# A change to a kernel

A Trainium2 kernel in Tile. Each change is traced through the code before it is run; then its result is given, and at the end why.

## The inputs

From the reference program:

~~~python
D_MODEL = 1024
BATCH = 1
SEQ = 512
DEPTH = 1
POOL_WIDTH = D_MODEL // 2
POOL_GROUPS = 4
POOL_GROUP_WIDTH = POOL_WIDTH // POOL_GROUPS
POOL_WINDOWS = (2, 4, 8, 16)
CONV_WIDTH = D_MODEL // 2
CONV_KERNEL = 31
N_BRANCHES = 2
IN_WIDTH = POOL_WIDTH + 2 * CONV_WIDTH + N_BRANCHES * D_MODEL
PEER_HEADS = 8
PEER_KEY_DIM = 256
PEER_HALF_DIM = PEER_KEY_DIM // 2
N_KEYS = 128
N_EXPERTS = N_KEYS * N_KEYS
PEER_TOPK_HALF = 16
PEER_TOPK = 16
PEER_CHUNK = 128
N_MOD = 6
EPS = 1e-6
kernel_name = "hybrid_pool_conformer_peer_adaln"
_drawn_inputs = setup_inputs
def setup_inputs(seed: int = 0) -> dict:
    key = jax.random.key(seed)
    ks = jax.random.split(key, 24)
    def nrm(k, shape, scale):
        return jax.random.normal(k, shape, jnp.float32) * scale
    def gain(k, shape):
        return 1.0 + 0.05 * jax.random.normal(k, shape, jnp.float32)
    L = DEPTH
    return {
        "x": nrm(ks[0], (BATCH, SEQ, D_MODEL), 1.0),
        "c": nrm(ks[1], (BATCH, D_MODEL), 1.0),
        "ada_w": nrm(ks[2], (L, D_MODEL, N_MOD * D_MODEL), 0.5 * D_MODEL ** -0.5),
        "ada_b": nrm(ks[3], (L, N_MOD * D_MODEL), 0.01),
        "norm1_g": gain(ks[4], (L, D_MODEL)),
        "w_in": nrm(ks[5], (L, D_MODEL, IN_WIDTH), D_MODEL ** -0.5),
        "b_in": nrm(ks[6], (L, IN_WIDTH), 0.01),
        "pool_w": nrm(ks[7], (L, POOL_GROUPS, POOL_GROUP_WIDTH, POOL_GROUP_WIDTH), POOL_GROUP_WIDTH ** -0.5),
        "pool_scale": gain(ks[8], (L, POOL_WIDTH)),
        "pool_up": nrm(ks[9], (L, POOL_WIDTH, D_MODEL), POOL_WIDTH ** -0.5),
        "dw_kernel": nrm(ks[10], (L, CONV_KERNEL, CONV_WIDTH), CONV_KERNEL ** -0.5),
        "dw_bias": nrm(ks[11], (L, CONV_WIDTH), 0.01),
        "conv_ln_g": gain(ks[12], (L, CONV_WIDTH)),
        "conv_ln_b": nrm(ks[13], (L, CONV_WIDTH), 0.01),
        "conv_out": nrm(ks[14], (L, CONV_WIDTH, D_MODEL), CONV_WIDTH ** -0.5),
        "w_out": nrm(ks[15], (L, D_MODEL, D_MODEL), D_MODEL ** -0.5),
        "norm2_g": gain(ks[16], (L, D_MODEL)),
        "w_query": nrm(ks[17], (L, D_MODEL, PEER_HEADS * PEER_KEY_DIM), D_MODEL ** -0.5),
        "sub_keys_1": nrm(ks[18], (L, N_KEYS, PEER_HALF_DIM), PEER_HALF_DIM ** -0.5),
        "sub_keys_2": nrm(ks[19], (L, N_KEYS, PEER_HALF_DIM), PEER_HALF_DIM ** -0.5),
        "expert_u": nrm(ks[20], (L, N_EXPERTS, D_MODEL), D_MODEL ** -0.5),
        "expert_v": nrm(ks[21], (L, N_EXPERTS, D_MODEL), PEER_HEADS ** -0.5),
        "final_g": gain(ks[22], (D_MODEL,)),
    }
def setup_inputs(seed=0):
    import zlib
    import numpy as np
    out = dict(_drawn_inputs(seed))
    spreads = {}
    factors = {'ada_b': 5.793,
     'norm1_g': 4.995,
     'b_in': 32.221,
     'pool_scale': 6.507,
     'dw_bias': 53.14,
     'conv_ln_g': 48.409,
     'conv_ln_b': 64.0,
     'norm2_g': 22.096}
    for name, (base, spread) in spreads.items():
        noise = np.random.default_rng([zlib.crc32(name.encode()), seed]).standard_normal(out[name].shape)
        drawn = base * np.exp(spread * noise) if base else spread * noise
        out[name] = __import__('jax').numpy.asarray(drawn.astype(out[name].dtype))
    for name, factor in factors.items():
        out[name] = (out[name] * factor).astype(out[name].dtype)
    return out
~~~

## The kernel

This version passes the check below.

~~~python
from contextlib import ExitStack
import concourse.bass as bass
import concourse.tile as tile
from concourse import mybir
from concourse.masks import make_identity
F32 = mybir.dt.float32
F16 = mybir.dt.float16
I32 = mybir.dt.int32
U32 = mybir.dt.uint32
AF = mybir.ActivationFunctionType
OP = mybir.AluOpType
AX = mybir.AxisListType
PSUM = bass.MemoryType.PSUM
P = 128
T = 512
D = 1024
NDC = D // P
NH = 8
TOPK = 16
HK = NH * TOPK
NB = 128
NA = T - NB
NTILE = 128
KCONV = 31
EPS = 1e-6
WS = 256.0
IWS = 1.0 / WS
VS = 64.0
GS = 4096.0
TG = 8
TST = 16
NS = 49
LAG, SPEND, DB, HOLD, VX = 3, 1.1, 3, 4, 1
LASTN = 3
XL = 124
GF = 0
GB = 3
TV = 4
SW = 0.9
SWE = 15
WSP = 0.25
ADAB = 3
FU = 3
BUD = 3.9
PL = ()
LNO = (1, 2, 2, 3, 4, 5, 6)
NPC = 6
EO = 0
POOLU = ((1, 1), (1, 2), (1, 3), (1, 5), (1, 7))
XA = 1
UL = 6
PEU = ()
BU, BV = 2.9, 0.7
STAIR = [TOPK // (a + 1) for a in range(TOPK)]
NCAND = sum(STAIR)
STARTS = [sum(STAIR[:a]) for a in range(TOPK)]
COLS = {}
_n = 0
for _name, _w in (("c", 8), ("ada_b", 48), ("norm1_g", 8), ("norm2_g", 8), ("b_in", 28),
                  ("pool_scale", 4), ("dw_bias", 4), ("conv_ln_g", 4), ("conv_ln_b", 4),
                  ("dw_kernel", 4 * KCONV)):
    COLS[_name] = (_n, _w)
    _n += _w
NCOLS = _n
def body(tc, xt, cols, c_row, ada_n, ada_t, win, pool_w, pup, cvo, wout, wq, keys, ut, un, vn, fg, out, dbg=None):
    nc = tc.nc
    V, A, G, PE, SP = nc.vector, nc.scalar, nc.gpsimd, nc.tensor, nc.sync
    es = ExitStack()
    const = es.enter_context(tc.tile_pool(name="const", bufs=1))
    stream = es.enter_context(tc.tile_pool(name="stream", bufs=1))
    dram = es.enter_context(tc.tile_pool(name="dram", bufs=1, space=bass.MemoryType.DRAM))
    ps_s = es.enter_context(tc.tile_pool(name="ps_s", bufs=2, space=PSUM))
    es.enter_context(tc.manual_schedule())
    def dump(name, ap):
        if dbg is not None and name in dbg:
            SP.dma_start(dbg[name], ap)
    def bc_row(ap, n):
        return bass.AP(tensor=ap.tensor, offset=ap.offset, ap=[[0, P], [1, n]])
    colt = const.tile([P, NCOLS], F32, name="colt")
    SP.dma_start(colt, cols)
    def col(name):
        o, w = COLS[name]
        return colt[:, o:o + w]
    ident = const.tile([P, P], F32, name="ident")
    make_identity(nc, ident)
    identh = const.tile([P, P], F16, name="identh")
    V.tensor_copy(identh, ident)
    ones_d = const.tile([P, P], F32, name="ones_d")
    V.memset(ones_d, 1.0 / D)
    ones_c = const.tile([P, P], F32, name="ones_c")
    V.memset(ones_c, 1.0 / 512)
    eps = const.tile([P, 1], F32, name="eps")
    V.memset(eps, EPS)
    warm = const.tile([P, 1], F32, name="warm")
    keyt = const.tile([P, 2, P], F32, name="keyt")
    h2hi = const.tile([P, NDC, T], F16, name="h2hi")
    h2lo = const.tile([P, NDC, T], F16, name="h2lo")
    h2b = const.tile([P, D], F32, name="h2b")
    gate2 = const.tile([P, D], F32, name="gate2")
    x1d = dram.tile([T // P, P, D], F32, name="x1d")
    wd = dram.tile([NA // TST, P, P, TST], F32, name="wd")
    def load_unit(src, bufs=4, pool=None):
        f = (pool or stream).tile([P, 1024], F32, name="unit_f", tag="f32", bufs=bufs)
        SP.dma_start(f, src)
        return f
    def high(f, scale, bufs=4, pool=None):
        hi = (pool or stream).tile([P, 1024], F16, name="unit_hi", tag="hi", bufs=bufs)
        A.activation(hi, f, AF.Copy, scale=scale)
        return hi
    def low(f, hi, scale, bufs=4, pool=None, eng=None):
        lo = (pool or stream).tile([P, 1024], F16, name="unit_lo", tag="lo", bufs=bufs)
        if eng is None:
            V.scalar_tensor_tensor(lo, f, scale, hi, op0=OP.mult, op1=OP.subtract)
        else:
            A.activation(f, f, AF.Copy, scale=scale)
            eng.tensor_tensor(lo, f, hi, op=OP.subtract)
        return hi, lo
    order = [8, 4, 9, 5, 0, 10, 6, 1, 11, 7, 2, 20, 21, 22, 3] + [23 + j for j in range(5)] + [12 + j for j in range(8)]
    units = [win[j] for j in order] + [pup[j] for j in range(4)] + [cvo[j] for j in range(4)]
    units += [wout[j] for j in range(8)] + [wq[j] for j in range(16)] + [ut[j] for j in range(NTILE)]
    loaded, highs, halves, used = {}, {}, {}, [0]
    def run_ahead(n, nl=4, nh=3, ns=2):
        for j in range(n, min(n + nl, len(units))):
            if j not in loaded:
                loaded[j] = load_unit(units[j])
        for j in range(n, min(n + nh, len(units))):
            if j not in highs:
                highs[j] = high(loaded[j], WS)
        for j in range(n, min(n + ns, len(units))):
            if j not in halves:
                halves[j] = low(loaded[j], highs[j], WS, eng=G if j in PL else None)
    def next_unit():
        n = used[0]
        used[0] += 1
        run_ahead(n)
        return halves.pop(n)
    def lows_ahead():
        run_ahead(used[0], nl=0, nh=0, ns=2)
    fill = []
    def spend(us, width=1):
        k = 0
        while us > 0 and fill:
            g = fill[k % min(width, len(fill))]
            try:
                us -= next(g)
                k += 1
            except StopIteration:
                fill.remove(g)
        return us
    def mm3(o, a, b, start, stop):
        PE.matmul(o, a[0], b[0], start=start, stop=False)
        PE.matmul(o, a[0], b[1], start=False, stop=False)
        PE.matmul(o, a[1], b[0], start=False, stop=stop)
    xs_ = ExitStack()
    xp = xs_.enter_context(tc.tile_pool(name="xp", bufs=1, side="right"))
    x_t = xp.tile([P, NDC, T], F32, name="x_t")
    fs = ExitStack()
    front = fs.enter_context(tc.tile_pool(name="front", bufs=1))
    pfs = ExitStack()
    psf = pfs.enter_context(tc.tile_pool(name="psf", bufs=1, space=PSUM))
    def ps():
        return psf.tile([P, 512], F32, name="mm", tag="mm", bufs=4)
    def dense(rhs, p=None):
        hi, lo = next_unit()
        p = ps()
        for k in range(NDC):
            s = slice(k * P, (k + 1) * P)
            mm3(p, (hi[:, s], lo[:, s]), (rhs[0][:, k], rhs[1][:, k]), k == 0, k == NDC - 1)
        return p
    crow = front.tile([P, D], F32, name="crow")
    SP.dma_start(crow, bc_row(c_row, D))
    A.activation(crow, crow, AF.Silu)
    cact = front.tile([P, NDC], F32, name="cact")
    A.activation(cact, col("c"), AF.Silu)
    mods = [const.tile([P, NDC], F32, name=f"mod{b}") for b in range(6)]
    sig = front.tile([P, 16, T], F32, name="sig")
    def load_ada(u):
        f = front.tile([P, D], F32, name="ada_f", tag="ada_f", bufs=ADAB)
        SP.dma_start(f, ada_t[u - 2 * NDC])
        return f
    def modulate(k, acol, scol, r, hi, lo):
        if k < NDC:
            V.scalar_tensor_tensor(sig[:, k], x_t[:, k], acol[:, k:k + 1], r, op0=OP.mult, op1=OP.mult)
            A.activation(hi[:, k], sig[:, k], AF.Identity, bias=scol[:, k:k + 1])
        if k:
            V.scalar_tensor_tensor(lo[:, k - 1], sig[:, k - 1], scol[:, k - 1:k], hi[:, k - 1],
                                   op0=OP.add, op1=OP.subtract)
    def first_units(n, psum, rhs, per_chunk, finish):
        outs = [psum() for _ in range(n)]
        n0 = used[0]
        used[0] += n
        for k in range(NDC + n):
            per_chunk(k)
            for j in range(n):
                c = k - 1 - j
                if 0 <= c < NDC:
                    hi, lo = halves[n0 + j]
                    s = slice(c * P, (c + 1) * P)
                    mm3(outs[j], (hi[:, s], lo[:, s]), (rhs[0][:, c], rhs[1][:, c]), c == 0, c == NDC - 1)
                    if c == NDC - 1:
                        halves[n0 + j] = None
                        finish(j, outs[j])
    yc = front.tile([P, 4, T], F32, name="yc")
    hhi = front.tile([P, NDC, T], F16, name="hhi")
    hlo = front.tile([P, NDC, T], F16, name="hlo")
    shift1, a1 = mods[0], mods[1]
    early = {}
    def start_load(j):
        if j < NDC:
            for b in range(2):
                n = (2 * j + b) % 6
                f = sig[:, 8 + 2 * n:10 + 2 * n] if n < 4 else yc[:, 2 * n - 8:2 * n - 6]
                f = early[b, j] = f.rearrange("p a b -> p (a b)")
                SP.dma_start(f, ada_n[b * NDC + j])
    pn1 = psf.tile([P, 512], F32, name="ssq", tag="st", bufs=2)
    for j in range(XA):
        start_load(j)
    for k in range(NDC):
        SP.dma_start(x_t[:, k], xt[:, k])
        sq = front.tile([P, 512], F32, name="sq", tag="rstd" if k == 0 else "sql", bufs=1 if k == 0 else 4)
        A.activation(sq, x_t[:, k], AF.Square)
        if k == 0:
            sq0 = sq
        elif k < NDC - 1:
            V.tensor_tensor(sq0, sq0, sq, op=OP.add)
    PE.matmul(pn1, ones_d, sq0, start=True, stop=False)
    PE.matmul(pn1, ones_d, sq, start=False, stop=True)
    for j in range(XA, 3):
        start_load(j)
    rstd = front.tile([P, 512], F32, name="rstd")
    A.activation(rstd, pn1, AF.Sqrt, bias=eps)
    b1 = front.tile([P, NDC], F32, name="b1")
    V.scalar_tensor_tensor(b1, col("ada_b")[:, 8:16], 1.0, col("norm1_g"), op0=OP.add, op1=OP.mult)
    pmod = psf.tile([P, 512], F32, name="pmod", tag="st", bufs=2)
    def start_mod(k):
        for b in range(2):
            f = early.pop((b, k))
            if (b, k) in PEU:
                for c in range(NDC):
                    PE.matmul(pmod[:, 2 * k + b:2 * k + b + 1], f[:, c * P:(c + 1) * P], cact[:, c:c + 1],
                              start=(c == 0), stop=(c == NDC - 1))
                mcol[b, k] = pmod[:, 2 * k + b:2 * k + b + 1]
            elif (b, k) in POOLU:
                m = mcol[b, k] = mods[b][:, k:k + 1]
                G.tensor_tensor(f, f, crow, op=OP.mult)
                A.activation(f, f, AF.Copy, accum_out=m)
            else:
                m = mcol[b, k] = mods[b][:, k:k + 1]
                V.scalar_tensor_tensor(f, f, 1.0, crow, op0=OP.mult, op1=OP.mult, accum_out=m)
        start_load(k + 3)
    mcol = {}
    bin_ = col("b_in")
    dwk = front.tile([P, 4 * KCONV], F32, name="dwk")
    V.tensor_scalar(dwk, col("dw_kernel"), IWS, None, op0=OP.mult)
    bws = front.tile([P, 4], F32, name="bws")
    V.tensor_scalar(bws, bin_[:, 4:8], WS, None, op0=OP.mult)
    PADC = KCONV - 1
    pw = front.tile([P, 4, P], F32, name="pw")
    rec = front.tile([P, 4, 16], F32, name="rec")
    for q in range(4):
        for i in range(16):
            G.memset(rec[:, q, i:i + 1], 1.0 / min(i + 1, 2 << q))
    mxhi = front.tile([P, 4, T], F16, name="mxhi")
    mxlo = front.tile([P, 4, T], F16, name="mxlo")
    ychi = front.tile([P, 4, T], F16, name="ychi")
    yclo = front.tile([P, 4, T], F16, name="yclo")
    def conv(q, g):
        y = ps_s.tile([P, 512], F32, name="s_ps", tag="s_ps", bufs=2)
        V.tensor_scalar(y, g[:, 0:T], dwk[:, q * KCONV:q * KCONV + 1], col("dw_bias")[:, q:q + 1],
                        op0=OP.mult, op1=OP.add)
        yield 0.6
        for i in range(1, KCONV):
            V.scalar_tensor_tensor(y, g[:, i:i + T], dwk[:, q * KCONV + i:q * KCONV + i + 1], y,
                                   op0=OP.mult, op1=OP.add)
            yield 0.68
        A.activation(yc[:, q], y, AF.Copy)
    def windows(q, p):
        pt = front.tile([P, 16 + T], F32, name="pt", bufs=2)
        G.memset(pt[:, :16], 0.0)
        A.activation(pt[:, 16:], p, AF.Identity, scale=IWS, bias=bin_[:, q:q + 1])
        cur, step = pt, 1
        while step < (2 << q):
            nx = front.tile([P, 16 + T], F32, name="win%d" % step, tag="pwa" if step in (1, 4) else "pwb", bufs=1)
            if 4 * step <= (2 << q):
                G.memset(nx[:, :16], 0.0)
            G.tensor_tensor(nx[:, 16:], cur[:, 16:], cur[:, 16 - step:16 - step + T], op=OP.add)
            cur, step = nx, 2 * step
        return cur, pt
    def pooled(q, cur, pt):
        df = front.tile([P, T], F32, name="df", tag="df", bufs=2)
        V.scalar_tensor_tensor(df, cur[:, 16:], 0.5 / (1 << q), pt[:, 16:], op0=OP.mult, op1=OP.subtract)
        V.tensor_tensor(df[:, :16], cur[:, 16:32], rec[:, q], op=OP.mult)
        V.tensor_tensor(df[:, :16], df[:, :16], pt[:, 16:32], op=OP.subtract)
        return df
    def pool_map(q, df):
        pm = ps()
        PE.matmul(pm, pw[:, q], df, start=True, stop=True)
        A.activation(mxhi[:, q], pm, AF.Copy, scale=col("pool_scale")[:, q:q + 1])
        V.scalar_tensor_tensor(mxlo[:, q], pm, col("pool_scale")[:, q:q + 1], mxhi[:, q],
                               op0=OP.mult, op1=OP.subtract)
    nada = [2 * NDC]
    adaf = []
    def ada_load():
        if nada[0] < 6 * NDC:
            adaf.append((nada[0], load_ada(nada[0])))
            nada[0] += 1
    def ada_step():
        if adaf:
            u, f = adaf.pop(0)
            b, j = divmod(u, NDC)
            G.tensor_tensor(f, f, crow, op=OP.mult)
            A.activation(f, f, AF.Copy, accum_out=mods[b][:, j:j + 1])
            if j == NDC - 1:
                G.tensor_tensor(mods[b], mods[b], col("ada_b")[:, b * 8:(b + 1) * 8], op=OP.add)
    lnorm = {}
    def ln_mean():
        lnorm["mu"] = psf.tile([P, 512], F32, name="mu", tag="st", bufs=2)
        ys = front.tile([P, 512], F32, name="ys", tag="sql", bufs=4)
        G.tensor_tensor(ys, yc[:, 0], yc[:, 1], op=OP.add)
        G.tensor_tensor(ys, ys, yc[:, 2], op=OP.add)
        lnorm["ys"] = ys
    def ln_mean2():
        PE.matmul(lnorm["mu"], ones_c, lnorm["ys"], start=True, stop=False)
        PE.matmul(lnorm["mu"], ones_c, yc[:, 3], start=False, stop=True)
    def ln_center():
        for q in range(4):
            V.tensor_tensor(yc[:, q], yc[:, q], lnorm["mu"], op=OP.subtract)
        lnorm["sq"] = []
        for q in range(4):
            sq = front.tile([P, 512], F32, name="sql", tag="sql", bufs=4)
            A.activation(sq, yc[:, q], AF.Square)
            lnorm["sq"].append(sq)
            if q in (1, 2):
                G.tensor_tensor(lnorm["sq"][0], lnorm["sq"][0], sq, op=OP.add)
    def ln_var():
        pv = psf.tile([P, 512], F32, name="var", tag="st", bufs=2)
        PE.matmul(pv, ones_c, lnorm["sq"][0], start=True, stop=False)
        PE.matmul(pv, ones_c, lnorm["sq"][3], start=False, stop=True)
        lnorm["r"] = front.tile([P, 512], F32, name="rstdc", tag="rstd")
        A.activation(lnorm["r"], pv, AF.Sqrt, bias=eps)
    def ln_scale():
        V.reciprocal(lnorm["r"], lnorm["r"])
        for q in range(4):
            V.tensor_tensor(yc[:, q], yc[:, q], lnorm["r"], op=OP.mult)
    def ln_silu():
        run_ahead(used[0], nl=3, nh=3, ns=2)
        for q in range(4):
            A.activation(yc[:, q], yc[:, q], AF.Silu, scale=col("conv_ln_g")[:, q:q + 1],
                         bias=col("conv_ln_b")[:, q:q + 1])
            A.activation(ychi[:, q], yc[:, q], AF.Copy)
    def ln_low():
        for q in range(4):
            V.tensor_tensor(yclo[:, q], yc[:, q], ychi[:, q], op=OP.subtract)
    LN = (ln_mean, ln_mean2, ln_center, ln_var, ln_scale, ln_silu, ln_low)
    at = {}
    def after(n, f, *a):
        at.setdefault(n, []).append((f, a))
    gated, wins, dfs = {}, {}, {}
    def do_df(q):
        dfs[q] = pooled(q, *wins[q])
    def do_map(q):
        pool_map(q, dfs[q])
    def start_chunk(k):
        e = max(0, k - NDC) + FU - EO
        run_ahead(0, nl=min(k + 2, FU) if k < 6 else FU + 3, nh=min(k + 1, FU) if k < NDC else e, ns=min(k, FU) if k <= NDC else e)
        if k == 0:
            start_mod(0)
            start_mod(1)
            V.reciprocal(rstd, rstd)
        if k + 2 < NDC:
            start_mod(k + 2)
        if k < NDC:
            s = slice(k, k + 1)
            V.tensor_tensor(shift1[:, s], mcol[0, k], col("ada_b")[:, s], op=OP.add)
            V.scalar_tensor_tensor(a1[:, s], mcol[1, k], col("norm1_g")[:, s], b1[:, s], op0=OP.mult, op1=OP.add)
        if k <= NDC:
            modulate(k, a1, shift1, rstd, hhi, hlo)
        if k == 6:
            ada_load()
            SP.dma_start(pw, pool_w)
            SP.dma_start(keyt, keys)
    def unit_out(n, p):
        j = order[n]
        budget = BUD
        if 8 <= j < 12:
            sg = gated[j - 8] = front.tile([P, T], F32, name="sg", bufs=2)
            A.activation(sg, p, AF.Sigmoid, scale=IWS, bias=bin_[:, j:j + 1])
        elif 4 <= j < 8:
            g = front.tile([P, PADC + T], F32, name="glu", bufs=4)
            G.memset(g[:, :PADC], 0.0)
            V.scalar_tensor_tensor(g[:, PADC:], p, bws[:, j - 4:j - 3], gated[j - 4], op0=OP.add, op1=OP.mult)
            fill.append(conv(j - 4, g))
            budget -= 0.7
        elif j < 4:
            wins[j] = windows(j, p)
            after(n + 2, do_df, j)
            after(n + 4, do_map, j)
        else:
            A.activation(sig[:, j - 12], p, AF.Sigmoid, scale=IWS, bias=bin_[:, j:j + 1])
        if n >= FU:
            lows_ahead()
        for f, a in at.get(n, []):
            f(*a)
            budget -= 0.8
        ada_step()
        ada_load()
        spend(budget, 2)
        if not fill and n > 12 and "c" not in lnorm:
            lnorm["c"] = n
            for k, f in zip(LNO, LN):
                after(n + k, f)
    first_units(FU, ps, (hhi, hlo), start_chunk, unit_out)
    dump("hhi", hhi)
    for n in range(FU, len(order)):
        unit_out(n, dense((hhi, hlo)))
    nu = len(order)
    if fill:
        spend(1e9, 2)
        for f in LN:
            f()
    dump("yc", yc)
    def half(rhs):
        hi, lo = next_unit()
        r = []
        for jj in range(2):
            p = ps()
            for k in range(4):
                s = slice(k * 256 + jj * P, k * 256 + (jj + 1) * P)
                mm3(p, (hi[:, s], lo[:, s]), (rhs[0][:, k], rhs[1][:, k]), k == 0, k == 3)
            r.append(p)
        return r
    for u in range(4):
        for jj, p in enumerate(half((mxhi, mxlo))):
            j = 2 * u + jj
            V.scalar_tensor_tensor(sig[:, j], p, IWS, sig[:, j], op0=OP.mult, op1=OP.mult)
        lows_ahead()
        for f, a in at.get(nu + u, []):
            f(*a)
        ada_step()
        ada_load()
    mghi, mglo = hhi, hlo
    mg_lows = []
    def mg_low(j, m):
        V.tensor_tensor(mglo[:, j], m, mghi[:, j], op=OP.subtract)
    for u in range(4):
        for jj, p in enumerate(half((ychi, yclo))):
            j = 2 * u + jj
            m = front.tile([P, T], F32, name="m", tag="sql", bufs=4)
            V.scalar_tensor_tensor(m, p, IWS, sig[:, 8 + j], op0=OP.mult, op1=OP.mult)
            G.tensor_tensor(m, m, sig[:, j], op=OP.add)
            A.activation(mghi[:, j], m, AF.Copy)
            mg_lows.append((j, m))
            if len(mg_lows) > 1:
                mg_low(*mg_lows.pop(0))
        lows_ahead()
        ada_step()
        ada_load()
    mg_low(*mg_lows.pop(0))
    while adaf or nada[0] < 6 * NDC:
        ada_step()
        ada_load()
    gate1, shift2, a2 = mods[2], mods[3], mods[4]
    V.tensor_scalar(gate1, gate1, IWS, None, op0=OP.mult)
    V.scalar_tensor_tensor(a2, a2, 1.0, col("norm2_g"), op0=OP.add, op1=OP.mult)
    pn2 = psf.tile([P, 512], F32, name="ssq2", tag="st", bufs=2)
    sqs = {}
    A.activation(warm, eps, AF.Sqrt)
    for j in range(NDC):
        p = dense((mghi, mglo))
        V.scalar_tensor_tensor(x_t[:, j], p, gate1[:, j:j + 1], x_t[:, j], op0=OP.mult, op1=OP.add)
        sqs[j] = front.tile([P, 512], F32, name="sq2", tag="sql", bufs=4) if j else yc[:, 0]
        A.activation(sqs[j], x_t[:, j], AF.Square)
        lows_ahead()
        if 0 < j < NDC - 1:
            G.tensor_tensor(sqs[0], sqs[0], sqs[j], op=OP.add)
    PE.matmul(pn2, ones_d, sqs[0], start=True, stop=False)
    PE.matmul(pn2, ones_d, sqs[NDC - 1], start=False, stop=True)
    dump("x1t", x_t)
    rstd2 = front.tile([P, 512], F32, name="rstd2", tag="rstd")
    A.activation(rstd2, pn2, AF.Sqrt, bias=eps)
    V.reciprocal(rstd2, rstd2)
    pfs.close()
    prs = ExitStack()
    psr = prs.enter_context(tc.tile_pool(name="psr", bufs=1, space=PSUM))
    def natural(src, dst, hf):
        p = psr.tile([P, 4, P], F32, name="nat", tag="w", bufs=3)
        for k in range(4):
            src(p[:, k], hf * 4 + k)
        A.activation(dst, p.rearrange("p a b -> p (a b)"), AF.Copy)
    def x1_piece(t, hf):
        xs = sig[:, 8 + 2 * t + hf] if t < 3 else xp.tile([P, 512], F32, name="xs", tag="xs", bufs=2)
        natural(lambda o, k: PE.transpose(o, x_t[:, k, t * P:(t + 1) * P], ident), xs, hf)
        SP.dma_start(x1d[t, :, hf * 512:(hf + 1) * 512], xs)
    pieces = [(x1_piece, (t, hf)) for t in range(4) for hf in range(2)]
    for f, a in pieces[:NPC]:
        f(*a)
    pieces = pieces[NPC:]
    n2 = used[0]
    def second_chunk(k):
        e = max(2, k - NDC + 2)
        run_ahead(n2, nl=min(k + 4, 6), nh=e + 1, ns=e)
        if k <= NDC:
            modulate(k, a2, shift2, rstd2, h2hi, h2lo)
    def q_tile():
        return psr.tile([P, 512], F32, name="q_ps", tag="q", bufs=2)
    firsts = {}
    first_units(2, q_tile, (h2hi, h2lo), second_chunk, firsts.__setitem__)
    fs.close()
    ring = es.enter_context(tc.tile_pool(name="ring", bufs=1, reuse_waits="tile"))
    bsel = es.enter_context(tc.tile_pool(name="bsel", bufs=1, reuse_waits="tile"))
    eidx = bsel.tile([P, HK], I32, name="eidx")
    bgate = bsel.tile([P, HK], F32, name="bgate")
    pre = bsel.tile([P, HK], F32, name="pre")
    rs = ExitStack()
    sel = rs.enter_context(tc.tile_pool(name="sel", bufs=1, reuse_waits="tile"))
    S = {}
    cur = {}
    def u_steps(n):
        while n > 0:
            if not cur:
                cur.update(i=len(S), k=0, w=next_unit(), p=ps_s.tile([P, 512], F32, name="s_ps", tag="s_ps", bufs=2)[:, 0:NA])
            k = cur["k"]
            hi, lo = cur["w"]
            s = slice(k * P, (k + 1) * P)
            mm3(cur["p"], (hi[:, s], lo[:, s]), (h2hi[:, k, NB:], h2lo[:, k, NB:]), k == 0, k == NDC - 1)
            cur["k"] += 1
            n -= 1
            if cur["k"] == UL:
                lows_ahead()
            if cur["k"] == NDC:
                sg = ring.tile([P, NA], F32, name="s_sb", tag="s_sb", bufs=NS)
                A.activation(sg, cur["p"], AF.Gelu_apprx_tanh, scale=IWS)
                S[cur["i"]] = sg
                cur.clear()
    i16 = sel.tile([P, TOPK, NH], F16, name="i16")
    for j in range(TOPK):
        G.memset(i16[:, j], float(j))
    i128 = sel.tile([P, P, TG], F16, name="i128")
    G.iota(i128, pattern=[[1, P], [0, TG]], base=0, channel_multiplier=0,
           allow_small_or_imprecise_dtypes=True)
    vals = [[sel.tile([P, NH, TOPK], F32, name=f"v{t}{s}") for s in range(2)] for t in range(4)]
    idxs = [[sel.tile([P, NH, TOPK], U32, name=f"i{t}{s}") for s in range(2)] for t in range(4)]
    def h2_piece(hf):
        def src(o, k):
            PE.matmul(o, h2hi[:, k, 0:P], identh, start=True, stop=False)
            PE.matmul(o, h2lo[:, k, 0:P], identh, start=False, stop=True)
        natural(src, h2b[:, hf * 512:(hf + 1) * 512], hf)
    gbs = {}
    def gate_bc(hf):
        gbs[hf] = xp.tile([P, 4, P], F32, name="gb", tag="xs", bufs=2)
        for k in range(4):
            A.activation(gbs[hf][:, k], mods[5][:, hf * 4 + k:hf * 4 + k + 1].to_broadcast([P, P]), AF.Copy)
    def gate_piece(hf):
        def src(o, k):
            PE.matmul(o, gbs[hf][:, k % 4], ident, start=True, stop=True)
        natural(src, gate2[:, hf * 512:(hf + 1) * 512], hf)
    pieces += [(f, (hf,)) for f in (h2_piece, gate_bc, gate_piece) for hf in range(2)]
    def top16(ch, sc):
        hd, hf = divmod(ch, 2)
        vi = [(vals[t][hf], idxs[t][hf], wqp.tile([P, P], F32, name="s2", bufs=4)) for t in range(4)]
        for t, (v, ix, s2) in enumerate(vi):
            V.max(v[:, hd, 0:8], sc[:, t])
        for t, (v, ix, s2) in enumerate(vi):
            V.max_index(ix[:, hd, 0:8], v[:, hd, 0:8], sc[:, t])
        for t, (v, ix, s2) in enumerate(vi):
            V.match_replace(s2, v[:, hd, 0:8], sc[:, t], -3.0e38)
        for t, (v, ix, s2) in enumerate(vi):
            V.max(v[:, hd, 8:16], s2)
        for t, (v, ix, s2) in enumerate(vi):
            V.max_index(ix[:, hd, 8:16], v[:, hd, 8:16], s2)
    top = sel.tile([P, 4, NH, TOPK], F32, name="top")
    pos = sel.tile([P, 4, NH, TOPK], U32, name="pos")
    def select(h0, t):
        v1, v2 = [v[:, h0:h0 + 4] for v in vals[t]]
        cand = sel.tile([P, 4, NCAND], F32, name="cand", bufs=2)
        def add(a0, na, nb, o0):
            o = cand[:, :, o0:o0 + na * nb].rearrange("p h (a b) -> p h a b", b=nb)
            V.tensor_tensor(o, v1[:, :, a0:a0 + na].unsqueeze(3).to_broadcast([P, 4, na, nb]),
                            v2[:, :, None, 0:nb].to_broadcast([P, 4, na, nb]), op=OP.add)
        for a in range(5):
            add(a, 1, STAIR[a], STARTS[a])
        add(5, 3, 2, STARTS[5])
        add(8, 8, 1, STARTS[8])
        yield 0.8
        hs = range(4)
        s2 = [sel.tile([P, NCAND], F32, name="c2", bufs=8) for h in hs]
        for h in hs:
            V.max(top[:, t, h0 + h, 0:8], cand[:, h])
        yield 0.5
        for h in hs:
            V.max_index(pos[:, t, h0 + h, 0:8], top[:, t, h0 + h, 0:8], cand[:, h])
        yield 0.5
        for h in hs:
            V.match_replace(s2[h], top[:, t, h0 + h, 0:8], cand[:, h], -3.0e38)
        yield 0.5
        for h in hs:
            V.max(top[:, t, h0 + h, 8:16], s2[h])
        yield 0.5
        for h in hs:
            V.max_index(pos[:, t, h0 + h, 8:16], top[:, t, h0 + h, 8:16], s2[h])
        yield 0.5
    wqs = ExitStack()
    wqp = wqs.enter_context(tc.tile_pool(name="wqp", bufs=1, reuse_waits="tile"))
    qs = {}
    for ch in range(17):
        if ch < 16:
            if ch < 2:
                p = firsts[ch]
            else:
                hi, lo = next_unit()
                p = q_tile()
                for k in range(NDC):
                    s = slice(k * P, (k + 1) * P)
                    mm3(p, (hi[:, s], lo[:, s]), (h2hi[:, k], h2lo[:, k]), k == 0, k == NDC - 1)
                lows_ahead()
                if ch == 15:
                    run_ahead(used[0], nl=4, nh=4, ns=3)
            qs[ch] = wqp.tile([P, 512], F32, name="qs", bufs=2)
            A.activation(qs[ch], p, AF.Copy, scale=IWS)
        if ch:
            p2 = psr.tile([P, 4, P], F32, name="sc_ps", tag="sc", bufs=1)
            for t in range(4):
                PE.matmul(p2[:, t], qs[ch - 1][:, t * P:(t + 1) * P], keyt[:, (ch - 1) % 2], start=True, stop=True)
            sc = wqp.tile([P, 4, P], F32, name="sc", bufs=3)
            A.activation(sc, p2, AF.Copy)
            top16(ch - 1, sc)
        if ch == 8:
            for t in range(4):
                fill.append(select(0, t))
        if ch < SWE:
            spend(SW)
        if pieces:
            f, a = pieces.pop(0)
            f(*a)
    assert not pieces
    dump("h2b", h2b)
    wqs.close()
    xs_.close()
    aT = sel.tile([P, 2, NA], F16, name="aT")
    gT = sel.tile([P, 2, NA], F16, name="gT")
    gL = sel.tile([P, NA], F32, name="gL")
    ss_ = ExitStack()
    sel2 = ss_.enter_context(tc.tile_pool(name="sel2", bufs=1, side="right", reuse_waits="tile"))
    def tree_sum(x, n):
        while n > 1:
            h = n // 2
            V.tensor_tensor(x[:, 0:h], x[:, 0:h], x[:, n - h:n], op=OP.add)
            n = n - h
            yield 0.07 + n * HK / 1024 * 0.55
    late = []
    slot = 0
    ex = sel2.tile([P, 4, NH, TOPK], F32, name="ex")
    sm = sel2.tile([P, 4, NH], F32, name="sm")
    gt = sel2.tile([P, 4, HK], F32, name="gt")
    def softmax():
        tv = top.rearrange("p t h k -> p (t h) k")
        V.tensor_tensor(ex.rearrange("p t h k -> p (t h) k"), tv, tv[:, :, 0:1].to_broadcast([P, 4 * NH, TOPK]),
                        op=OP.subtract)
        late.append((exps, (), slot))
        yield 0.6
    def exps():
        A.activation(ex, ex, AF.Exp)
        fill.insert(0, gates())
    def gates():
        sv = sm.rearrange("p t h -> p (t h)")
        V.tensor_reduce(sv, ex.rearrange("p t h k -> p (t h) k"), axis=AX.X, op=OP.add)
        V.reciprocal(sv, sv)
        yield 0.9
        for t in range(4):
            o = bgate if t == 0 else gt[:, t]
            V.tensor_tensor(o.rearrange("p (k h) -> p k h", h=NH), ex[:, t].rearrange("p h k -> p k h"),
                            sm[:, t, None, :].to_broadcast([P, TOPK, NH]), op=OP.mult)
            done.add(t)
            yield 0.2
    done = set()
    def decode(t, sel2):
        pf = sel2.tile([P, HK], F16, name="pf", bufs=2 if t else 1)
        V.tensor_copy(pf.rearrange("p (k h) -> p k h", h=NH), pos[:, t].rearrange("p h k -> p k h"))
        ge = sel2.tile([P, 15, HK], F16, name="ge", tag="ge", bufs=DB if t else 1)
        yield 0.2
        for j in range(15):
            V.tensor_scalar(ge[:, j], pf, float(STARTS[j + 1]), 64.0 + STAIR[j], op0=OP.is_ge, op1=OP.mult)
            if j % 5 == 4:
                yield 0.5
        yield from tree_sum(ge, 15)
        gi = sel2.tile([P, HK], I32, name="gi", bufs=2 if t else 1)
        ra = sel2.tile([P, 2, HK], F16, name="ra", bufs=2 if t else 1)
        V.tensor_copy(gi, ge[:, 0])
        yield 0.15
        V.tensor_single_scalar(gi, gi, 6, op=OP.arith_shift_right)
        yield 0.15
        V.tensor_copy(ra[:, 0], gi)
        yield 0.15
        V.scalar_tensor_tensor(pf, ra[:, 0], 64.0, pf, op0=OP.mult, op1=OP.add)
        yield 0.2
        V.tensor_tensor(ra[:, 1], pf, ge[:, 0], op=OP.subtract)
        yield 0.15
        it = sel2.tile([P, 2, HK], F16, name="it", bufs=3 if t else 1)
        for s in range(2):
            ixh = sel2.tile([P, TOPK, NH], F16, name="ixh", bufs=2 if t else 1)
            V.tensor_copy(ixh, idxs[t][s].rearrange("p h a -> p a h"))
            eq = sel2.tile([P, TOPK, HK], F16, name="eq", tag="ge", bufs=DB if t else 1)
            V.tensor_tensor(eq.rearrange("p a (k h) -> p a k h", h=NH),
                            ra[:, s].rearrange("p (k h) -> p k h", h=NH)[:, None].to_broadcast([P, TOPK, TOPK, NH]),
                            i16[:, :, None, :].to_broadcast([P, TOPK, TOPK, NH]), op=OP.is_equal)
            yield 1.3
            V.tensor_tensor(eq.rearrange("p a (k h) -> p a k h", h=NH),
                            eq.rearrange("p a (k h) -> p a k h", h=NH),
                            ixh[:, :, None, :].to_broadcast([P, TOPK, TOPK, NH]), op=OP.mult)
            yield 1.2
            yield from tree_sum(eq, TOPK)
            V.tensor_copy(it[:, s], eq[:, 0])
            yield 0.1
        if t == 0:
            ef = sel2.tile([P, HK], F32, name="ef", bufs=1)
            V.scalar_tensor_tensor(ef, it[:, 0], 128.0, it[:, 1], op0=OP.mult, op1=OP.add)
            V.tensor_copy(eidx, ef)
            dump("eidx", eidx)
            dump("bgate", bgate)
            return
        late.append((turn, (t, it), slot))
    def turn(t, it):
        c0 = (t - 1) * P
        assert t in done
        for s in range(2):
            pt_ = psr.tile([P, P], F16, name="tp", tag="q", bufs=2)
            PE.transpose(pt_, it[:, s], identh)
            A.activation(aT[:, s, c0:c0 + P], pt_, AF.Copy)
        pt_ = psr.tile([P, P], F32, name="tpg", tag="sc", bufs=1)
        PE.transpose(pt_, gt[:, t], ident)
        A.activation(gT[:, 0, c0:c0 + P], pt_, AF.Copy, scale=GS)
        V.scalar_tensor_tensor(gL[:, c0:c0 + P], pt_, GS, gT[:, 0, c0:c0 + P], op0=OP.mult, op1=OP.subtract)
        A.activation(gT[:, 1, c0:c0 + P], gL[:, c0:c0 + P], AF.Copy)
    def one_hots(g):
        t0 = g * TG
        o1, o2, oh = [wpool.tile([P, P, TG], F16, name=n, bufs=2) for n in ("o1", "o2", "oh")]
        ol = wpool.tile([P, P, TV], F16, name="ol", bufs=2)
        la = wpool.tile([P, TG - TV, P], F16, name="la", bufs=2)
        def bc(ap, n=TG):
            return ap[:, None, t0:t0 + n].to_broadcast([P, P, n])
        V.tensor_tensor(o2, bc(aT[:, 1]), i128, op=OP.is_equal)
        V.tensor_tensor(o1, bc(aT[:, 0]), i128, op=OP.is_equal)
        V.tensor_tensor(oh, o2, bc(gT[:, 0]), op=OP.mult)
        V.tensor_tensor(ol, o2[:, :, 0:TV], bc(gT[:, 1], TV), op=OP.mult)
        return o1, o2, oh, ol, la
    def lows(g, o):
        t0 = g * TG
        for t in range(TV, TG):
            A.activation(o[4][:, t - TV], o[1][:, :, t], AF.Copy, scale=gL[:, t0 + t:t0 + t + 1])
    wst = [None]
    def w_build(g, o):
        o1, o2, oh, ol, la = o
        t0 = g * TG
        if t0 % TST == 0:
            wst[0] = wpool.tile([P, P, TST], F32, name="wst", bufs=2)
        for q in range(TG // 4):
            p = psr.tile([P, 4, P], F32, name="w_ps", tag="w", bufs=3)
            for j in range(4):
                t = q * 4 + j
                PE.matmul(p[:, j], oh[:, :, t], o1[:, :, t], start=True, stop=False)
                PE.matmul(p[:, j], ol[:, :, t] if t < TV else la[:, t - TV], o1[:, :, t], start=False, stop=True)
            c = t0 % TST + q * 4
            A.activation(wst[0][:, :, c:c + 4].rearrange("p i t -> p t i"), p, AF.Copy, scale=1.0 / GS)
        if (t0 + TG) % TST == 0:
            SP.dma_start(wd[t0 // TST], wst[0])
    def selection():
        for t in range(4):
            yield from select(4, t)
        yield from softmax()
        fill.append(decodes(1, 3))
        fill.append(decodes(2))
    def decodes(*ts):
        for t in ts:
            yield from decode(t, sel2)
    fill.append(selection())
    slot = 0
    while fill or late:
        u_steps(4)
        slot += 1
        while late and late[0][2] + LAG <= slot:
            f, a, _ = late.pop(0)
            f(*a)
        if slot > 1:
            spend(SPEND, 2)
    ss_.close()
    fill.append(decode(0, sel))
    ws_ = ExitStack()
    wpool = ws_.enter_context(tc.tile_pool(name="wpool", bufs=1, side="right", reuse_waits="tile"))
    NG = NA // TG
    hots = one_hots(0)
    owed = 0.0
    lows(0, hots)
    left = [max(0, (NS - HOLD - len(S)) * NDC)]
    for g in range(NG):
        nxt = one_hots(g + 1) if g + 1 < NG else None
        n = left[0] // (NG - g)
        left[0] -= n
        u_steps(n)
        w_build(g, hots)
        if nxt:
            lows(g + 1, nxt)
        owed = spend(owed + WSP)
        hots = nxt
    assert not fill
    u_steps((NS - len(S)) * NDC - cur.get("k", 0))
    ws_.close()
    rs.close()
    prs.close()
    main = es.enter_context(tc.tile_pool(name="main", bufs=1, reuse_waits="tile"))
    psv = es.enter_context(tc.tile_pool(name="psv", bufs=1, space=PSUM))
    bw = main.tile([P, HK], F32, name="bw")
    bacc = main.tile([P, D], F32, name="bacc")
    acc = [[psv.tile([P, 512], F32, name=f"acc{t}{h}") for h in range(2)] for t in range(NA // P)]
    W8 = 8
    NBUF = 4
    def gather(n):
        t = main.tile([P, D], F32, name="gat", tag="gat", bufs=NBUF)
        k = n % HK
        G.indirect_dma_start(out=t, out_offset=None, in_=un if n < HK else vn,
                             in_offset=bass.IndirectOffsetOnAxis(ap=eidx[:, k:k + 1], axis=0))
        return t
    gat = {}
    def b_step(n):
        for m in range(n, min(n + NBUF, 2 * HK)):
            if m not in gat:
                gat[m] = gather(m)
        t = gat.pop(n)
        gat[n] = None
        if n < HK:
            V.scalar_tensor_tensor(t, t, 1.0, h2b, op0=OP.mult, op1=OP.mult, accum_out=pre[:, n:n + 1])
            return
        k = n - HK
        if k == 0:
            A.activation(bw, pre, AF.Gelu_apprx_tanh)
            V.tensor_tensor(bw, bw, bgate, op=OP.mult)
            V.tensor_scalar(bacc, t, bw[:, 0:1], None, op0=OP.mult)
        else:
            V.scalar_tensor_tensor(bacc, t, bw[:, k:k + 1], bacc, op0=OP.mult, op1=OP.add)
    vl, vs, gs, wr = {}, {}, {}, {}
    def v_ahead(i, nl, ns):
        own = len(S) < NTILE or i == 0
        if not own:
            nl, ns = nl + VX, ns + VX
        kw = dict(bufs=2, pool=main) if own else {}
        kh = dict(bufs=3, pool=main) if own else {}
        for j in range(i, min(i + nl, NTILE)):
            if j not in vl:
                vl[j] = load_unit(vn[j * P:(j + 1) * P, :], **kw)
        for j in range(i, min(i + ns, NTILE)):
            if j not in vs:
                vs[j] = low(vl[j], high(vl[j], VS, **kh), VS, **kh)
    def w_load(b):
        if b < NTILE // W8 and b not in wr:
            wr[b] = main.tile([P, NA // TST, W8, TST], F32, name="wr", bufs=2)
            SP.dma_start(wr[b].rearrange("p c i t -> p c (i t)"),
                         wd[:, :, b * W8:(b + 1) * W8, :].rearrange("c p i t -> p c (i t)"))
    def g_tile(i):
        if i >= NTILE:
            return
        g = main.tile([P, NA], F32, name="g", bufs=2)
        V.tensor_tensor(g.rearrange("p (c t) -> p c t", t=TST), S[i].rearrange("p (c t) -> p c t", t=TST),
                        wr[i // W8][:, :, i % W8, :], op=OP.mult)
        ghi = main.tile([P, NA], F16, name="ghi", bufs=GB)
        glo = main.tile([P, NA], F16, name="glo", bufs=GB)
        A.activation(ghi, g, AF.Copy)
        V.tensor_tensor(glo, g, ghi, op=OP.subtract)
        gs[i] = ghi, glo
    def rows_out(t):
        x = xr[t]
        E = G if t == 0 else V
        y = main.tile([P, D], F32, name="y", tag="gat", bufs=NBUF)
        sq = main.tile([P, D], F32, name="ysq", tag="gat", bufs=NBUF)
        r = main.tile([P, 2], F32, name="rsd", bufs=2)
        hs = [slice(h * 512, (h + 1) * 512) for h in range(2)]
        for h in range(2):
            if t == 0:
                E.tensor_tensor(y[:, hs[h]], bacc[:, hs[h]], gate2[:, hs[h]], op=OP.mult)
            else:
                V.scalar_tensor_tensor(y[:, hs[h]], acc[t - 1][h], 1.0 / VS, gate2[:, hs[h]], op0=OP.mult, op1=OP.mult)
            E.tensor_tensor(y[:, hs[h]], y[:, hs[h]], x[:, hs[h]], op=OP.add)
            A.activation(sq[:, hs[h]], y[:, hs[h]], AF.Square, accum_out=r[:, h:h + 1])
            E.tensor_tensor(y[:, hs[h]], y[:, hs[h]], fgt[:, hs[h]], op=OP.mult)
        E.tensor_tensor(r[:, 0:1], r[:, 0:1], r[:, 1:2], op=OP.add)
        A.activation(r[:, 0:1], r[:, 0:1], AF.Sqrt, scale=1.0 / D, bias=eps)
        V.reciprocal(r[:, 0:1], r[:, 0:1])
        A.activation(y[:, hs[0]], y[:, hs[0]], AF.Copy, scale=r[:, 0:1])
        if t == 0:
            A.activation(y[:, hs[1]], y[:, hs[1]], AF.Copy, scale=r[:, 0:1])
        else:
            V.tensor_scalar(y[:, hs[1]], y[:, hs[1]], r[:, 0:1], None, op0=OP.mult)
        for h in range(2):
            SP.dma_start(out[t * P:(t + 1) * P, hs[h]], y[:, hs[h]])
    v_ahead(0, 2, 2)
    w_load(0)
    w_load(1)
    g_tile(0)
    g_tile(1)
    def v_mul(i, t, st, sp, halves=(0, 1)):
        vhi, vlo = vs[i]
        ghi, glo = gs[i]
        ts_ = slice(t * P, (t + 1) * P)
        for h in halves:
            PE.matmul(acc[t][h], ghi[:, ts_], vhi[:, h * 512:(h + 1) * 512], start=st, stop=False)
            PE.matmul(acc[t][h], ghi[:, ts_], vlo[:, h * 512:(h + 1) * 512], start=False, stop=False)
        for h in halves:
            PE.matmul(acc[t][h], glo[:, ts_], vhi[:, h * 512:(h + 1) * 512], start=False, stop=sp)
    bn, due = 0, 0.0
    for i in range(NTILE - LASTN):
        due += BU if len(S) < NTILE else BV
        if len(S) < NTILE:
            u_steps(NDC)
        v_ahead(i, 3, 2)
        if i % W8 == 0 and i:
            w_load(i // W8 + 1)
        g_tile(i + 2)
        for t in range(NA // P):
            v_mul(i, t, i == 0, False)
        vs[i] = gs[i] = None
        while bn < min(int(due), 2 * HK):
            b_step(bn)
            bn += 1
        if i == XL:
            fgt = main.tile([P, D], F32, name="fgt", tag="f32", bufs=2)
            SP.dma_start(fgt, bc_row(fg, D))
            xr = {0: main.tile([P, D], F32, name="xr", tag="f32", bufs=2)}
            SP.dma_start(xr[0], x1d[0])
    while bn < 2 * HK:
        b_step(bn)
        bn += 1
    for t in (1, 2, 3):
        xr[t] = load_unit(x1d[t])
    i = NTILE - LASTN
    v_ahead(i, LASTN, LASTN)
    for j in range(i, NTILE):
        if j not in gs:
            g_tile(j)
    rows_out(0)
    for t in range(NA // P):
        for h in range(2):
            for j in range(i, NTILE):
                v_mul(j, t, False, j == NTILE - 1, (h,))
        rows_out(t + 1)
    es.close()
def layouts(inputs):
    import numpy as np
    a = {k: np.asarray(v) for k, v in inputs.items()}
    def colv(v):
        return v.reshape(-1, P).T
    def lhs_units(w):
        n = w.shape[1] // P
        return w.reshape(NDC, P, n, P).transpose(2, 1, 0, 3).reshape(n, P, D)
    def half_units(w):
        return w.reshape(4, P, 4, 256).transpose(2, 1, 0, 3).reshape(4, P, D)
    nat, tra = lhs_units(a["ada_w"][0][:, :2 * D]), a["ada_w"][0][:, :2 * D].T.reshape(2 * NDC, P, D)
    cols = {n: colv(a[n].reshape(-1)) for n in ("c", "ada_b", "norm1_g", "norm2_g", "b_in", "pool_scale",
                                                "dw_bias", "conv_ln_g", "conv_ln_b")}
    cols["dw_kernel"] = a["dw_kernel"][0].reshape(KCONV, 4, P).transpose(2, 1, 0).reshape(P, 4 * KCONV)
    d = {
        "xt": a["x"][0].T.reshape(NDC, P, T).transpose(1, 0, 2),
        "cols": np.concatenate([cols[n] for n in COLS], axis=1),
        "c_row": a["c"].reshape(1, D),
        "ada_n": np.stack([nat[b * NDC + k] if (b, k) in PEU else tra[b * NDC + k]
                           for b in range(2) for k in range(NDC)]),
        "ada_t": a["ada_w"][0][:, 2 * D:].T.reshape(4 * NDC, P, D),
        "win": lhs_units(a["w_in"][0]),
        "pool_w": a["pool_w"][0].transpose(1, 0, 2),
        "pup": half_units(a["pool_up"][0]),
        "cvo": half_units(a["conv_out"][0]),
        "wout": lhs_units(a["w_out"][0]),
        "wq": lhs_units(a["w_query"][0]),
        "keys": np.stack([a["sub_keys_1"][0].T, a["sub_keys_2"][0].T], axis=1),
        "ut": a["expert_u"][0].reshape(NTILE, P, NDC, P).transpose(0, 3, 2, 1).reshape(NTILE, P, D),
        "un": a["expert_u"][0],
        "vn": a["expert_v"][0],
        "fg": a["final_g"].reshape(1, D),
    }
    return {k: np.ascontiguousarray(v) for k, v in d.items()}
def kernel(**inputs):
    import concourse.bacc as bacc
    from concourse.bass_utils import run_bass_kernel_spmd
    arrays = layouts(inputs)
    nc = bacc.Bacc("TRN2", target_bir_lowering=False, num_devices=1)
    aps = {k: nc.dram_tensor(k, v.shape, mybir.dt.from_np(v.dtype), kind="ExternalInput").ap()
           for k, v in arrays.items()}
    out = nc.dram_tensor("out", (T, D), F32, kind="ExternalOutput").ap()
    with tile.TileContext(nc, schedule_with_timeline_sim=True) as tc:
        body(tc, out=out, **aps)
    r = run_bass_kernel_spmd(nc, [arrays], core_ids=[0])
    return r.results[0]["out"].reshape(1, T, D)
~~~

## The check

Each version is built for the chip and then run in the instruction-level simulator with its race detector on. The run must end, and the outputs must be finite and agree with the reference within bounds. A version can fail by a data race, a semaphore race, a deadlock, NaN or inf, wrong values, a read of memory that it has not written, or a refusal by the build. The simulator fills memory that was never written with NaN and refuses most reads of bytes that still belong to an earlier tile. Tile gives a tile its slot at its first write; tiles of one tag take their slots in the order in which the code first writes them, while other ready work may be reordered; a deadlock over slots is found when the kernel is built.

## Change 1, to the kernel above

~~~diff
--- before.py
+++ after.py
@@ -865,30 +865,33 @@
         A.activation(ghi, g, AF.Copy)
         V.tensor_tensor(glo, g, ghi, op=OP.subtract)
         gs[i] = ghi, glo
+    hs = [slice(h * 512, (h + 1) * 512) for h in range(2)]
+    rows = {}
+    def rows_half(t, h):
+        if h == 0:
+            rows[t] = (main.tile([P, D], F32, name="y", tag="gat", bufs=NBUF),
+                       main.tile([P, D], F32, name="ysq", tag="gat", bufs=NBUF),
+                       main.tile([P, D], F32, name="yfg", tag="gat", bufs=NBUF),
+                       main.tile([P, 2], F32, name="rsd", bufs=2))
+        y, sq, z, r = (a[:, hs[h]] if a.shape[1] == D else a[:, h:h + 1] for a in rows[t])
+        E = V if t else G
+        if t == 0:
+            E.tensor_tensor(y, bacc[:, hs[h]], gate2[:, hs[h]], op=OP.mult)
+        else:
+            V.scalar_tensor_tensor(y, acc[t - 1][h], 1.0 / VS, gate2[:, hs[h]], op0=OP.mult, op1=OP.mult)
+        E.tensor_tensor(y, y, xr[t][:, hs[h]], op=OP.add)
+        A.activation(sq, y, AF.Square, accum_out=r)
+        E.tensor_tensor(z, y, fgt[:, hs[h]], op=OP.mult)
     def rows_out(t):
-        x = xr[t]
-        E = G if t == 0 else V
-        y = main.tile([P, D], F32, name="y", tag="gat", bufs=NBUF)
-        sq = main.tile([P, D], F32, name="ysq", tag="gat", bufs=NBUF)
-        r = main.tile([P, 2], F32, name="rsd", bufs=2)
-        hs = [slice(h * 512, (h + 1) * 512) for h in range(2)]
-        for h in range(2):
-            if t == 0:
-                E.tensor_tensor(y[:, hs[h]], bacc[:, hs[h]], gate2[:, hs[h]], op=OP.mult)
-            else:
-                V.scalar_tensor_tensor(y[:, hs[h]], acc[t - 1][h], 1.0 / VS, gate2[:, hs[h]], op0=OP.mult, op1=OP.mult)
-            E.tensor_tensor(y[:, hs[h]], y[:, hs[h]], x[:, hs[h]], op=OP.add)
-            A.activation(sq[:, hs[h]], y[:, hs[h]], AF.Square, accum_out=r[:, h:h + 1])
-            E.tensor_tensor(y[:, hs[h]], y[:, hs[h]], fgt[:, hs[h]], op=OP.mult)
-        E.tensor_tensor(r[:, 0:1], r[:, 0:1], r[:, 1:2], op=OP.add)
+        y, _, z, r = rows[t]
+        V.tensor_tensor(r[:, 0:1], r[:, 0:1], r[:, 1:2], op=OP.add)
         A.activation(r[:, 0:1], r[:, 0:1], AF.Sqrt, scale=1.0 / D, bias=eps)
         V.reciprocal(r[:, 0:1], r[:, 0:1])
-        A.activation(y[:, hs[0]], y[:, hs[0]], AF.Copy, scale=r[:, 0:1])
-        if t == 0:
-            A.activation(y[:, hs[1]], y[:, hs[1]], AF.Copy, scale=r[:, 0:1])
-        else:
-            V.tensor_scalar(y[:, hs[1]], y[:, hs[1]], r[:, 0:1], None, op0=OP.mult)
         for h in range(2):
+            if t == 3 and h == 1:
+                V.tensor_scalar(y[:, hs[h]], z[:, hs[h]], r[:, 0:1], None, op0=OP.mult)
+            else:
+                A.activation(y[:, hs[h]], z[:, hs[h]], AF.Copy, scale=r[:, 0:1])
             SP.dma_start(out[t * P:(t + 1) * P, hs[h]], y[:, hs[h]])
     v_ahead(0, 2, 2)
     w_load(0)
@@ -934,12 +937,16 @@
     for j in range(i, NTILE):
         if j not in gs:
             g_tile(j)
-    rows_out(0)
+    for h in range(2):
+        rows_half(0, h)
     for t in range(NA // P):
         for h in range(2):
             for j in range(i, NTILE):
                 v_mul(j, t, False, j == NTILE - 1, (h,))
-        rows_out(t + 1)
+        rows_half(t + 1, 0)
+        rows_out(t)
+        rows_half(t + 1, 1)
+    rows_out(NA // P)
     es.close()
 def layouts(inputs):
     import numpy as np
~~~

### Trace

1. The diff, hunk by hunk.
 - Hunk 1a: `rows_half(t, h)` is new. At h == 0 it names `y`, `ysq` and `yfg` under tag `gat` (bufs=NBUF, that is 4) and `rsd` (bufs=2). It reads `bacc` or `acc[t-1][h]`, `gate2`, `xr[t]` and `fgt`.
 - Hunk 1b: `rows_out(t)` now only adds the two sums in `r`, takes sqrt and reciprocal, scales `z` into `y`, and issues two stores. The add in `r` is on V for t = 0 (it was on G). The V scaling remains only for t == 3, h == 1.
 - Hunk 2: the tail calls `rows_half(0,0)` and `rows_half(0,1)`. For t = 0..2 it then runs the matmuls, `rows_half(t+1,0)`, `rows_out(t)`, `rows_half(t+1,1)`. At the end it calls `rows_out(3)`.

2. Operands of `rows_half`. `a.shape[1] == D` holds for the three [128,1024] tiles, giving 512-column slices. `rsd` is [128,2] and gives `a[:, h:h+1]`, a [128,1] accumulator output. For t == 0 the engine is G with `bacc`, `gate2`, `xr[0]` and `fgt`, all SBUF. For t > 0 V reads one PSUM operand, `acc[t-1][h]`, and one SBUF operand, which the Trainium skill's PSUM page allows (at most one tensor input from PSUM). Every operand is legal.

3. Values. `z` = y * fg, with `y` taken before it is overwritten. `rows_out` computes y = z * r, where r = 1/sqrt(sum/D + eps). Old code multiplied `y` by `fgt` in place and then by r, so the result is the same. `r[:,0:1] + r[:,1:2]` needs both halves of row t. Row 0 has both before the loop. Row t+1 gets half 1 after `rows_out(t)` and before `rows_out(t+1)`. The arithmetic closes.

4. PSUM. `rows_half(t+1,0)` reads `acc[t][0]` and `rows_half(t+1,1)` reads `acc[t][1]`. Both h loops of `v_mul` are already issued, each ending with `j == NTILE - 1` as stop. Six `acc` tiles of 2 KiB occupy six banks, and each bank's reader depends on its last matmul. No conflict arises.

5. Tag `rsd`, bufs=2. First writes are r0, r1, r2, r3. r2's first write is in `rows_half(2,0)`, and r0's last reader is the scaling in `rows_out(0)`, an earlier trip. r3 follows `rows_out(1)` in the same way. At most two are live, so this fits.

6. Tag `gat`, bufs=4, before the tail. The loops that call `b_step(bn)` (the one inside the main loop over i, and `while bn < 2 * HK` for any left over) consume all 256 gathers before `rows_out` or `rows_half` is traced. Each gather's last reader is its own `b_step`. All four slots are therefore recoverable when row 0 starts.

7. Tag `gat`, row 0. First writes in code order are y0, sq0, z0, from `E.tensor_tensor(y, bacc...)`, `A.activation(sq, y, AF.Square...)` and `E.tensor_tensor(z, y, fgt...)`. Call the slots s0, s1, s2. Last accessors:
 - sq0: the Square of `rows_half(0,1)`, before the loop.
 - z0: `A.activation(y[:, hs[1]], z[:, hs[1]], AF.Copy, scale=r[:, 0:1])` in `rows_out(0)`.
 - y0: the second `SP.dma_start(out[...])` in `rows_out(0)`.

8. Row 1, `rows_half(1,0)`, which comes before `rows_out(0)`. y1 takes s3. For sq1, does any slot stand free? With a free pool, s1 is free since sq0 is finished. With strict rotation sq1 would need s0, which y0 still holds. The more generous reading is followed: sq1 takes s1.

9. z1 is next, written by `E.tensor_tensor(z, y, fgt[:, hs[h]], op=OP.mult)` on V. Slots: s0 holds y0, s1 holds sq1, s2 holds z0, s3 holds y1. y1 is read by this same instruction. sq1 is written again by the Square of `rows_half(1,1)`, which is later. z0 and y0 are released only by `rows_out(0)`, also later. Nothing traced ahead of z1's write frees a slot, so five tiles are needed at that point: y0, z0, y1, sq1, z1.

10. Could `rows_out(0)` run ahead of z1's write and free s2? Its chain starts with `V.tensor_tensor(r[:, 0:1], r[:, 0:1], r[:, 1:2], op=OP.add)` on V, then Sqrt on A, `V.reciprocal` on V, then two Copies on A. Both V instructions are behind z1's write in the V stream as coded. The body runs under `es.enter_context(tc.manual_schedule())`, which by its name leaves the code's order as the engine order. The Trainium skill says the VectorE queue is strict FIFO. With the order kept, z1 waits for z0's release, z0's release waits for the A Copies, these wait for `V.reciprocal`, and that waits behind z1 on V. The cycle closes.

11. Would a reordering scheduler avoid it? The V add and reciprocal are ready and touch no new `gat` tile, so moving them ahead would release z0 and let z1 through. The printed code does not show how `manual_schedule` treats a blocked instruction. That remains the only escape. Under strict rotation the wait starts one tile earlier, at sq1 on A, and the scaling of y0 sits behind sq1 on A, so the cycle is there too.

12. Was the old code within the count? Each `rows_out(t)` took two tiles and finished with both before the next row's first write, so two rows filled four slots and every reused slot was released by earlier instructions. The new third tile and the interleaving remove that property.

13. Remaining places. `xr[1..3]` come from `load_unit(x1d[t])` in `stream`, tag `f32`, 4 slots, and stay live as before. `xr[0]` and `fgt` fill both slots of `main`'s `f32`, with no later tile there since `own` is false by then. The `y` overwrite follows Square and the `z` product through tracked dependencies. No new SBUF is taken, because `yfg` shares the tag and size of `gat`. Rows 2 and 3 repeat the shape of step 9.

14. Weighing. Values, PSUM, `rsd` and space close. The slot demand at z1 is five against four, with every release behind it in program order. That points to a cycle over slots, found while the kernel is built. The doubt is only whether the schedule may lift `rows_out(0)` past the blocked write. The forecast is a deadlock.

Verdict before the run: it deadlocks (chance of passing: 8 in 100).

### Result

The version deadlocked.

~~~text
DeadlockException: Deadlock detected!
Tile yfg_14913 (needed by I-14918, InstTensorTensor from kernel.py::884) is waiting for a slot of tag 'gat' of pool 'main' (bufs=4); all of that tag's slots are held by y_14881, y_14911, yfg_14883, ysq_14912.
If the tiles on a line above must be live at the same time, raise bufs= for their tag or give some of them another tag.
  line 993, in kernel: with tile.TileContext(nc, schedule_with_timeline_sim=True) as tc:
~~~

## Trying a fix

Steps 9 and 10 found this fault. `yfg_14913` is z1, and the message's holders `y_14881`, `yfg_14883`, `y_14911` and `ysq_14912` are y0, z0, y1 and sq1 on the four slots of `gat`. A repair must leave two tiles per row there, and `ysq`, never read, is the one to move.

~~~diff
--- before.py
+++ after.py
@@ -871,8 +871,8 @@
         if h == 0:
             rows[t] = (main.tile([P, D], F32, name="y", tag="gat", bufs=NBUF),
-                       main.tile([P, D], F32, name="ysq", tag="gat", bufs=NBUF),
                        main.tile([P, D], F32, name="yfg", tag="gat", bufs=NBUF),
                        main.tile([P, 2], F32, name="rsd", bufs=2))
-        y, sq, z, r = (a[:, hs[h]] if a.shape[1] == D else a[:, h:h + 1] for a in rows[t])
+        y, z, r = (a[:, hs[h]] if a.shape[1] == D else a[:, h:h + 1] for a in rows[t])
+        sq = main.tile([P, 512], F32, name="ysq", tag="hi", bufs=3)
         E = V if t else G
         if t == 0:
@@ -884,5 +884,5 @@
         E.tensor_tensor(z, y, fgt[:, hs[h]], op=OP.mult)
     def rows_out(t):
-        y, _, z, r = rows[t]
+        y, z, r = rows[t]
         V.tensor_tensor(r[:, 0:1], r[:, 0:1], r[:, 1:2], op=OP.add)
         A.activation(r[:, 0:1], r[:, 0:1], AF.Sqrt, scale=1.0 / D, bias=eps)
~~~

Rows t and t+1 now need y and z each, four tiles for four slots, and `rows_out(t)` precedes the first writes of row t+2. The Square output takes 512 F32 columns, 2 KiB, the size of the 1024 F16 columns of `main`'s `hi` slots, so no space is added. `v_ahead` uses those slots only at i == 0 or while `len(S) < NTILE`, long before the tail. The remaining risk is a second fault behind the deadlock, which looks small. Chance of passing: 91 in 100.

The patched version passed the check.

The run confirms that `ysq` in `hi` frees enough `gat` slots for the interleaved rows; the patched version was not run on a chip. It cures the fault without added order and keeps the change's overlap; row 2's `y` still waits for a slot of row 0. "A repair must leave two tiles per row there" is too strong: the message also offers "raise bufs=", if the space allows.

## Why change 1 failed

The deciding rule comes from the section on the check and from the message: a tile takes its slot at its first write and waits while all slots of its tag are held. Under `manual_schedule` the release stood behind the waiting write. Before the change, `rows_out(t)` took two `gat` tiles and traced every access to them before the next row's first write, so each reused slot was released by earlier instructions.

On a chip. The build stops while the instructions are being ordered, so no program exists and nothing reaches a chip.

The trace in hindsight. The forecast was right. Step 9 decided it with its count of "five tiles" against four slots, and the deadlock and the pass of the patched version both agree with that count.

Step 8 left open free pool or strict rotation. Row 1's `ysq` holds a slot in the message, so the free-pool reading fits, and the earlier wait that step 11 names for strict rotation did not occur. Step 10 rested on a guess, that `manual_schedule` "by its name leaves the code's order as the engine order". The result settles step 11's doubt as far as needed: `rows_out(0)` was not lifted past the blocked write.

To carry over. When a change interleaves two rows that used to run one after the other and adds a tile to a shared tag, count the live tiles at each first write against `bufs`, and check that no release which that write needs must itself wait for it, through an engine's order or through data; a release that stands before the write in the code is the plain case.
